# Two adaptively modulated gated attention layers with pooling, convolution and key selection

A Trainium2 kernel in raw Bass, and a series of changes to it. Each change is traced through the code, then its result is given.

SP streams weight slabs through a four-slot `raw` ring and modulation units through the four slots of `ada`. The Scalar engine rounds each slab to `whi`, the Vector engine makes the remainder `wlo`, and TensorE sums three products per chunk into two alternating PSUM banks `Z`. For the modulation vectors the Vector engine adds 16 units per piece into one half of `acc`, TensorE reduces that half over partitions into `O`, and GpSimd clears it for the piece after next. Each engine runs its own instruction stream, and counted semaphores such as `ada_done`, `ada_in`, `mod_sum`, `z_free` and `lo_done` order the streams.

## The inputs

The reference program's inputs, by name, type and shape:

~~~text
x: float32 [1, 256, 2048]
c: float32 [1, 2048]
norm_g: float32 [2, 2048]
ada_w: float32 [2, 2048, 6144]
ada_b: float32 [2, 6144]
w_out: float32 [2, 2048, 2048]
ev_w_in: float32 [1, 2048, 6144]
pool_w: float32 [1, 4, 256, 256]
pool_scale: float32 [1, 1024]
moba_qn: float32 [1, 128]
moba_kn: float32 [1, 128]
od_w_in: float32 [1, 2048, 7752]
dsa_qn: float32 [1, 128]
dsa_kn: float32 [1, 128]
conv_w: float32 [1, 31, 1024]
conv_b: float32 [1, 1024]
conv_ln_g: float32 [1, 1024]
conv_ln_b: float32 [1, 1024]
~~~

## The kernel

This version passes the check below. Parts that the changes do not touch are left out, as marked.

~~~python
from contextlib import ExitStack
import concourse.bass as bass
from concourse import mybir
F32 = mybir.dt.float32
F32R = mybir.dt.float32r
ALU = mybir.AluOpType
ACT = mybir.ActivationFunctionType
AX_X = mybir.AxisListType.X
P = 128
D_MODEL = 2048
SEQ = 256
HALF = D_MODEL // 2
KC = D_MODEL // P
HC = HALF // P
QT = SEQ // P
EPS = 1e-6
BIG = 2.56e32
NEG_INF = -1e30
DSA_SEL = SEQ // 4
IDX_HEADS = 8
IDX_DIM = 64
CONV_WIDTH = 31
PAD = CONV_WIDTH - 1
KEYS = P + SEQ
U0, Q0, V0, G0, O0 = 0, 8, 24, 32, 48
AB1, QI1, KW1, Q1, V1, G1, O1 = 64, 80, 84, 85, 101, 109, 125
N_SLABS = 141
AHEAD = 2
PIECE = 1024
UNITS = D_MODEL // P
PIECES = [(0, 0), (0, 1), (0, 2), (0, 3), (1, 0), (1, 1), (1, 2), (0, 4), (0, 5), (1, 3), (1, 4), (1, 5)]
PIECE_STEP = {4: 0, 5: 8, 6: 16, 7: 40, 8: 48, 9: 56, 10: 117, 11: 125}
SHIFT = {0: (0, 1), 1: (4, 5)}
SCALE = {0: (2, 3), 1: (6, 9)}
GATE = {0: 7, 1: 10}
C_C = 0
C_NORM = C_C + KC
C_ADAB = C_NORM + 2 * KC
C_PSC = C_ADAB + len(PIECES) * HC
C_QK = C_PSC + HC
C_CW = C_QK + 4
C_CB = C_CW + HC * CONV_WIDTH
C_LG = C_CB + HC
C_LB = C_LG + HC
N_PAR = C_LB + HC
def units_at(w):
    for piece, w0 in PIECE_STEP.items():
        if w0 <= w < w0 + UNITS // 2:
            return UNITS * piece + 2 * (w - w0)
    return None
def conv_plan():
    ops = [(2 * m + s, k) for m in range(HC // 2) for k in range(CONV_WIDTH) for s in range(2)]
    plan, n = {}, 0
    for w in range(68, 111):
        take = 8 if w <= 84 else 5 if w <= 100 else 2 if w <= 108 else 8
        plan[w] = ops[n:n + take]
        for j, _ in plan[w]:
            assert w > AB1 + 2 * j + 1
        n += take
    assert n >= len(ops)
    return plan
def build(nc, xT, params, pool_w, w_slabs, ada_units, x1_dram, outT):
    ctx = ExitStack()
    with ctx:
        def sb(name, shape, dt=F32):
            return ctx.enter_context(nc.sbuf_tensor(name, shape, dt))
        def sem(name):
            return ctx.enter_context(nc.semaphore(name))
# ... lines 69 to 77 left out
        X = sb("X", [P, KC, SEQ])
        V = sb("V", [P, QT, HALF])
        Y = sb("Y", [P, HC, SEQ])
        U = sb("U", [P, HC, PAD + SEQ])
        T = sb("T", [P, 2, SEQ])
        SG = sb("SG", [P, 2, SEQ])
        SP = sb("SP", [P, 2, KEYS])
        PTs = sb("PTs", [P, 2, KEYS])
        PD = sb("PD", [P, 2, QT, P])
        KD = sb("KD", [P, QT, P])
        D = sb("D", [P, KEYS])
        MK = sb("MK", [P, KEYS])
        DS = sb("DS", [P, 2, KEYS])
        ident = sb("ident", [P, P])
        ones = sb("ones", [P, P])
        QI = sb("QI", [P, IDX_HEADS // 2, SEQ])
        KW = sb("KW", [P, SEQ])
        KI = sb("KI", [P, SEQ])
# ... lines 96 to 110 left out
        psum = [ctx.enter_context(nc.psum_tensor(f"bank{i}", [P, 512], F32)) for i in range(8)]
        Z, S, PT, O, M, XB = psum[0:2], psum[2:4], psum[4], psum[5], psum[6], psum[7]
        PW = V[:].rearrange("p a (b c) -> p (a b) c", c=512).rearrange("p g (k n) -> p g k n", k=2)
# ... lines 114 to 121 left out
        z_free = [sem(f"z_free{i}") for i in range(2)]
        ada_done = sem("ada_done")
        acc_zero = sem("acc_zero")
        mod_sum = sem("mod_sum")
# ... lines 126 to 144 left out
        ghi_done, glo_done = sem("ghi_done"), sem("glo_done")
        gain_ready = sem("gain_ready")
        xr_in = [sem(f"xr_in{i}") for i in range(2)]
        store = [sem(f"store{i}") for i in range(4)]
        d_ready, pool_mm, pool_out = sem("d_ready"), sem("pool_mm"), sem("pool_out")
        vt_done, v_copied = sem("vt_done"), sem("v_copied")
        kdiag, kb_done, kmul = sem("kdiag"), sem("kb_done"), sem("kmul")
        ds_ready, scored, s_added, max_done = sem("ds_ready"), sem("scored"), sem("s_added"), sem("max_done")
        exp_done, pdiag, pt_done, pt_copied = sem("exp_done"), sem("pdiag"), sem("pt_done"), sem("pt_copied")
        pv_done, o_copied = sem("pv_done"), sem("o_copied")
        u_done = sem("u_done")
        wt_done, wi_ready = sem("wt_done"), sem("wi_ready")
        ki_in, cm_ready = sem("ki_in"), sem("cm_ready")
        logit, relu, score, mask_ready = sem("logit"), sem("relu"), sem("score"), sem("mask_ready")
        conv_seq = sem("conv_seq")
        mean_mm, ln_sub, ln_sq, var_mm = sem("mean_mm"), sem("ln_sub"), sem("ln_sq"), sem("var_mm")
        ln_mul, ln_act, ln_out = sem("ln_mul"), sem("ln_act"), sem("ln_out")
        N_TAPS = HC * CONV_WIDTH
        block = ctx.enter_context(nc.Block())
        def run(eng, w0, w1, step):
            with eng.Fori(0, (w1 - w0) // 2) as t:
                step(w0, t)
                step(w0 + 1, t)
            if (w1 - w0) % 2:
                step(w1 - 1, None)
        def now(w, t):
            return w if t is None else w + 2 * t
        def half_slot(w, half):
            return (2 * w + half) % 4
        def half_uses(w, half, t):
            n = (2 * w + half) // 4 + 1
            return n if t is None else n + t
        def x_written(eng, layer, count):
            last = (O0, O1)[layer] + count - 1
            for w in (last - 1, last):
                eng.wait_ge(z_free[w % 2], w // 2 + 2)
        def bank_uses(w, t):
            return w // 2 if t is None else w // 2 + t
        @block.sync
        def _(sp):
            sp.sem_inc(lo_done, 4)
            sp.sem_inc(ada_done, 4)
            sp.dma_start(par[:], params).then_inc(par_in, 16)
            sp.dma_start(X[:], xT).then_inc(x_in, 16)
            def load_units(n, t):
                for u in range(2):
                    slot = (n + u) % 4
                    unit = n + u if t is None else n + u + 4 * t
                    sp.wait_ge(ada_done, unit + 1)
                    sp.dma_start(ada[:, slot, :], ada_units[bass.ds(unit, 1)].rearrange("a p n -> p (a n)"))\
                      .then_inc(ada_in[slot], 16)
            def load_slab(w, t):
                for half in range(2):
                    slot = half_slot(w, half)
                    sp.wait_ge(lo_done, 2 * now(w, t) + half + 1)
                    sp.dma_start(raw[:, slot], w_slabs[bass.ds(now(w, t), 1), :, 8 * half:8 * half + 8, :]
                                 .rearrange("a p k n -> p (a k) n")).then_inc(raw_in[slot], 16)
            load_units(0, None)
            load_units(2, None)
            with sp.Fori(0, 11) as t:
                load_units(4, t)
                load_units(6, t)
            load_slab(0, None)
            load_slab(1, None)
            with sp.Fori(0, 4) as t:
                load_units(48, t)
                load_units(50, t)
            def step(w, t):
                load_slab(w + 2, t)
                if units_at(w) is not None:
                    load_units(units_at(w), t)
            for w0, w1 in ((0, 24), (24, 40), (40, 64), (64, 117), (117, 133), (133, N_SLABS - 2)):
                run(sp, w0, w1, step)
        @block.gpsimd
        def _(pool):
            n = [0]
            def own(ins):
                n[0] += 1
                ins.then_inc(pool_self, 1)
                pool.wait_ge(pool_self, n[0])
            pool.dma_start(PW, pool_w).then_inc(pw_in, 16)
            pool.memset(acc[:, 0, :], 0.0).then_inc(acc_zero, 1)
            pool.memset(acc[:, 1, :], 0.0).then_inc(acc_zero, 1)
            pool.memset(ones[:], 1.0).then_inc(const, 1)
            own(pool.memset(ident[:], 0.0))
            pool.affine_select(out=ident[:], in_=ident[:], compare_op=ALU.not_equal, fill=1.0, base=0,
                               pattern=[[-1, P]], channel_multiplier=1).then_inc(const, 1)
            pool.memset(U[:, :, 0:PAD], 0.0).then_inc(const, 1)
            pool.iota(rc[:], pattern=[[1, 16]], base=1, channel_multiplier=0,
# ... lines 234 to 239 left out
            def clear(piece):
                pool.wait_ge(mod_sum, piece - 1)
                pool.memset(acc[:, piece % 2, :], 0.0).then_inc(acc_zero, 1)
            def slopes(layer):
                mask = D if layer == 0 else MK
                for h in range(HC):
                    a = HC * layer + h
                    if a >= 2:
                        pool.wait_ge(s_added, a - 1)
                    pool.tensor_scalar(DS[:, a % 2, :], mask[:], 2.0 ** -(h + 1), None, ALU.mult)\
                        .then_inc(ds_ready, 1)
            def load_x(layer, m):
                src = xT if layer == 0 else x1_dram
                if m < 2:
                    pool.wait_ge(glo_done, KC * (layer + 1))
                else:
                    x_written(pool, layer, 4 * (m - 1))
                pool.dma_start(Y[:, 4 * (m % 2):4 * (m % 2) + 4, :], src[:, 4 * m:4 * m + 4, :])\
                    .then_inc(xr_in[m % 2], 16)
            def store_x(layer, m):
                x_written(pool, layer, 4 * (m + 1))
                pool.dma_start((x1_dram if layer == 0 else outT)[:, 4 * m:4 * m + 4, :],
                               X[:, 4 * m:4 * m + 4, :]).then_inc(store[m], 16)
            clear(2)
            clear(3)
            clear(4)
            clear(5)
            clear(6)
            slopes(0)
            pool.wait_ge(pv_done, HC)
            own(pool.memset(PTs[:, 0, :], 0.0))
            for c0, c1, q0 in ((0, P, 0), (P, KEYS, P)):
                pool.affine_select(out=PTs[:, 0, c0:c1], in_=PTs[:, 0, c0:c1], compare_op=ALU.is_ge,
                                   fill=NEG_INF, base=q0, pattern=[[-1, c1 - c0]],
                                   channel_multiplier=1).then_inc(cm_ready, 1)
            clear(7)
            load_x(0, 0)
            load_x(0, 1)
            clear(8)
            store_x(0, 0)
            load_x(0, 2)
            clear(9)
            store_x(0, 1)
            load_x(0, 3)
            store_x(0, 2)
            store_x(0, 3)
            clear(10)
            clear(11)
            pool.wait_ge(z_free[KW1 % 2], KW1 // 2 + 2)
            pool.dma_start(KI[IDX_DIM:2 * IDX_DIM, :], KW[0:IDX_DIM, :]).then_inc(ki_in, 16)
            pool.wait_ge(mask_ready, 1)
            slopes(1)
            for m in range(4):
                pool.wait_ge(store[m], 16)
            load_x(1, 0)
            load_x(1, 1)
            store_x(1, 0)
            load_x(1, 2)
            store_x(1, 1)
            load_x(1, 3)
            store_x(1, 2)
            store_x(1, 3)
            for m in range(4):
                pool.wait_ge(store[m], 32)
        @block.scalar
        def _(act):
            act.sem_inc(pe_half, 4)
            n = [0]
            def own(ins):
                n[0] += 1
                ins.then_inc(act_seq, 1)
                act.wait_ge(act_seq, n[0])
            def hi(w, t):
                for half in range(2):
                    slot = half_slot(w, half)
                    act.wait_ge(raw_in[slot], 16 * half_uses(w, half, t))
                    act.wait_ge(pe_half, 2 * now(w, t) + half + 1)
                    act.activation(whi[:, slot], raw[:, slot], ACT.Copy).then_inc(hi_done, 1)
            def product(w, t):
                act.wait_ge(pe_half, 2 * now(w, t) + 2 + 4)
            def root(i, cols):
                act.wait_ge(var_ready, i + 1)
                act.activation(st[:, 1, 0:cols], st[:, 0, 0:cols], ACT.Sqrt).then_inc(root_done, 1)
            def square_x(i, j):
                if i >= 2:
                    act.wait_ge(stat_done, i - 1)
                act.activation(T[:, i % 2, :], X[:, j, :], ACT.Square).then_inc(sq_done, 1)
            def make_h(layer):
                act.wait_ge(gain_ready, 2 * (layer + 1))
                for j in range(KC):
                    sh = SHIFT[layer][j // HC] * HC + j % HC
                    act.wait_ge(xr_done, KC * layer + j + 1)
                    act.activation(X[:, j, :], X[:, j, :], ACT.Identity, bias=mod[:, sh:sh + 1],
                                   scale=hgain[:, j:j + 1]).then_inc(h_done, 1)
                    act.wait_ge(h_done, KC * layer + j + 1)
                    act.activation(hhi[:, j, :], X[:, j, :], ACT.Copy).then_inc(hhi_done, 1)
            def step_u(w, t):
                hi(w + AHEAD, t)
                product(w, t)
                act.activation(U[:, bass.ds(now(w, t) - U0, 1), PAD:PAD + SEQ].rearrange("p a t -> p (a t)"),
                               Z[w % 2][:, 0:SEQ], ACT.Copy).then_inc(z_free[w % 2], 1)
            def step_qk(w, t, q0, kind, layer):
                hi(w + AHEAD, t)
                product(w, t)
                gain = qgain[:, layer:layer + 1] if kind == "q" else 1.0
                act.activation(X[:, bass.ds(now(w, t) - q0, 1), :].rearrange("p a t -> p (a t)"),
                               Z[w % 2][:, 0:SEQ], ACT.Copy, scale=gain)
                act.activation(T[:, w % 2, :], Z[w % 2][:, 0:SEQ], ACT.Square).then_inc(z_free[w % 2], 1)
            def evict_v(w):
                product(w, None)
                act.activation(T[:, w % 2, :], Z[w % 2][:, 0:SEQ], ACT.Copy).then_inc(z_free[w % 2], 1)
            def tanh_gate(w, t, g0, layer):
                product(w, t)
                i = KC * layer + now(w, t) - g0
                if t is not None or i >= 2:
                    act.wait_ge(gated, i - 1)
                act.activation(T[:, w % 2, :], Z[w % 2][:, 0:SEQ], ACT.Tanh, scale=0.5).then_inc(tanh_done, 1)
            def round_gated(w, t, g0, layer):
                c = now(w, t) - g0
                act.wait_ge(gated, KC * layer + c + 1)
                act.activation(ghi[:, bass.ds(c, 1), :].rearrange("p a t -> p (a t)"), SG[:, w % 2, :],
                               ACT.Copy).then_inc(ghi_done, 1)
            def step_g(w, t, g0, layer):
                hi(w + AHEAD, t)
                tanh_gate(w, t, g0, layer)
                round_gated(w - 1, t, g0, layer)
            def attend(layer, i):
                if 0 <= i < HC:
                    a = HC * layer + i
# ... lines 369 to 383 left out
            def pool_evict(g):
                act.wait_ge(pool_mm, g + 1)
                for o in range(2):
                    j = 2 * g + o
                    act.activation(Y[:, j, :], PT[:, o * SEQ:(o + 1) * SEQ], ACT.Copy,
                                   scale=par[:, C_PSC + j:C_PSC + j + 1]).then_inc(pool_out, 1)
# ... lines 390 to 412 left out
            run(act, 18, V0, lambda w, t: step_qk(w, t, Q0, "k", 0))
            for w in range(V0, G0 + 5):
                hi(w + AHEAD, None)
                if w < G0:
                    evict_v(w)
                else:
                    tanh_gate(w, None, G0, 0)
                if w == V0:
                    pool_evict(3)
                    root(1, 2 * KC)
                attend(0, w - V0 - 3)
                if w > G0:
                    round_gated(w - 1, None, G0, 0)
            step_g(37, None, G0, 0)
            run(act, 38, O0, lambda w, t: step_g(w, t, G0, 0))
            def step_o0(w, t):
                hi(w + AHEAD, t)
                j = now(w, t) - O0 - 1
                act.wait_ge(z_free[(w - 1) % 2], bank_uses(w - 1, t) + 2)
                act.wait_ge(stat_done, KC + j - 1)
                act.activation(T[:, (w - 1) % 2, :], X[:, bass.ds(j, 1), :].rearrange("p a t -> p (a t)"),
                               ACT.Square).then_inc(sq_done, 1)
            round_gated(O0 - 1, None, G0, 0)
            hi(O0 + AHEAD, None)
            step_o0(49, None)
            run(act, 50, AB1, step_o0)
            act.wait_ge(z_free[(AB1 - 1) % 2], (AB1 - 1) // 2 + 2)
            act.wait_ge(stat_done, 2 * KC - 2)
            act.activation(T[:, 1, :], X[:, KC - 1, :], ACT.Square).then_inc(sq_done, 1)
            root(2, QT)
            make_h(1)
            def step_ab(w, t):
                hi(w + AHEAD, t)
                product(w, t)
                pair = (w - AB1) // 2
                if w % 2 == 0:
                    if t is not None or pair > 0:
                        act.wait_ge(u_done, pair if t is None else pair + t)
                    act.activation(T[:, 0, :], Z[0][:, 0:SEQ], ACT.Copy, scale=0.5).then_inc(z_free[0], 1)
                else:
                    act.activation(T[:, 1, :], Z[1][:, 0:SEQ], ACT.Tanh, scale=0.5).then_inc(z_free[1], 1)
            step_ab(64, None)
            step_ab(65, None)
            run(act, 66, QI1, step_ab)
            def step_qi(w, t):
                hi(w + AHEAD, t)
                product(w, t)
                act.activation(QI[:, bass.ds(now(w, t) - QI1, 1), :].rearrange("p a t -> p (a t)"),
                               Z[w % 2][:, 0:SEQ], ACT.Copy).then_inc(z_free[w % 2], 1)
            run(act, QI1, KW1, step_qi)
            hi(KW1 + AHEAD, None)
            product(KW1, None)
# ... lines 465 to 499 left out
            round_gated(O1 - 1, None, G1, 1)
            hi(O1 + AHEAD, None)
            run(act, O1 + 1, N_SLABS - AHEAD, lambda w, t: hi(w + AHEAD, t))
        @block.tensor
        def _(pe):
            for b in range(2):
                pe.sem_inc(z_free[b], 1)
            mm = nc.tensor.matmul
            def slab(w, t, ahi, alo, each=None):
                out = Z[w % 2][:, 0:SEQ]
                pe.wait_ge(z_free[w % 2], bank_uses(w, t) + 1)
                for half in range(2):
                    s = half_slot(w, half)
                    pe.wait_ge(lo_done, 2 * now(w, t) + half + 1 + 4)
                    for k in range(8):
                        c = 8 * half + k
                        if each is not None:
                            pe.wait_ge(hlo_done, each + c + 1)
                        mm(out, whi[:, s, k, :], ahi[:, c, :], start=(c == 0), stop=False)
                        mm(out, whi[:, s, k, :], alo[:, c, :], start=False, stop=False)
                        last = mm(out, wlo[:, s, k, :], ahi[:, c, :], start=False, stop=(c == KC - 1))
                    last.then_inc(pe_half, 1)
            def slab_h(w, t):
                slab(w, t, hhi, hlo)
            def slab_g(w, t):
                slab(w, t, ghi, glo)
            def sum_squares(slot, first, last):
                for q in range(QT):
                    ins = mm(M[:, q:q + 1], T[:, slot, q * P:(q + 1) * P], ones[:, 0:1],
                             start=(first and q == 0), stop=last, skip_group_check=True)
                return ins
            def x_stat(i, slot=None, runtime=None):
                pe.wait_ge(sq_done, (i if runtime is None else runtime) + 1)
                sum_squares(i % 2, i % KC == 0, i % KC == KC - 1).then_inc(stat_done, 1)
            def spread_token(i):
                pe.wait_ge(diag_ready, i + 1)
                for q in range(QT):
                    ins = mm(XB[:, q * P:(q + 1) * P], ones[:], KD[:, q, :], start=True, stop=True)
                ins.then_inc(spread, 1)
            def reduce_piece(p):
                pe.wait_ge(ada_done, UNITS * (p + 1) + 4)
                if p >= 1:
                    pe.wait_ge(mod_done, p)
                if p >= 7:
                    pe.wait_ge(o_copied, HC if p < 10 else 2 * HC)
                for j in range(HC):
                    ins = mm(O[:, j:j + 1], acc[:, p % 2, j * P:(j + 1) * P], ones[:, 0:1],
                             start=True, stop=True)
                ins.then_inc(mod_sum, 1)
            def qk_stats(w, t, q0):
                pe.wait_ge(z_free[w % 2], bank_uses(w, t) + 2)
                for q in range(QT):
                    ins = mm(M[:, bass.ds(q * KC + now(w, t) - q0, 1)], T[:, w % 2, q * P:(q + 1) * P],
                             ones[:, 0:1], start=True, stop=True)
                ins.then_inc(qk_stat, 1)
            def pool_product(g):
                pe.wait_ge(d_ready, g + 1)
                if g:
                    pe.wait_ge(pool_out, 2 * g)
                for o in range(2):
                    for k in range(2):
                        ins = mm(PT[:, o * SEQ:(o + 1) * SEQ], PW[:, g, k, o * P:(o + 1) * P],
                                 Y[:, 2 * g + k, :], start=(k == 0), stop=(k == 1))
                ins.then_inc(pool_mm, 1)
            def turn_v(w, layer, v0):
                pe.wait_ge(z_free[w % 2], w // 2 + 2)
                n = HC * layer + w - v0
                if n:
                    pe.wait_ge(v_copied, n)
                for q in range(QT):
                    ins = nc.tensor.transpose(XB[:, q * P:(q + 1) * P], T[:, w % 2, q * P:(q + 1) * P], ident[:])
                ins.then_inc(vt_done, 1)
            def attend(layer, i):
                if 0 <= i + 1 < HC:
                    a = HC * layer + i + 1
                    pe.wait_ge(kdiag, a + 1)
                    if a:
                        pe.wait_ge(kmul, a)
                    for q in range(QT):
                        ins = mm(M[:, q * P:(q + 1) * P], ones[:], KD[:, q, :], start=True, stop=True)
                    ins.then_inc(kb_done, 1)
# ... lines 581 to 632 left out
            def slab_stat(q0):
                def step(w, t):
                    slab_h(w, t)
                    qk_stats(w - 1, t, q0)
                return step
            slab_h(8, None)
            reduce_piece(4)
# ... lines 640 to 649 left out
            run(pe, 18, V0, slab_stat(Q0))
            for w in range(V0, G0 + 5):
                slab_h(w, None)
                if w == V0:
                    qk_stats(w - 1, None, Q0)
                    reduce_piece(6)
                    pool_product(3)
                elif w <= G0:
                    turn_v(w - 1, 0, V0)
                attend(0, w - V0 - 3)
# ... lines 660 to 669 left out
            def slab_x(w, t):
                slab_g(w, t)
                x_stat(KC + w - O0 - 2, runtime=KC + now(w, t) - O0 - 2)
# ... lines 673 to 675 left out
            slab_x(57, None)
            run(pe, 58, AB1, slab_x)
            reduce_piece(9)
            x_stat(2 * KC - 2)
# ... lines 680 to 708 left out
                if w == 112:
                    spread_token(2)
                if w == 113:
                    pe.wait_ge(ln_sq, 1)
                    for j in range(HC):
                        for q in range(QT):
                            ins = mm(M[:, q:q + 1], U[:, j, q * P:(q + 1) * P], ones[:, 0:1],
                                     start=(j == 0 and q == 0), stop=(j == HC - 1), skip_group_check=True)
                    ins.then_inc(var_mm, 1)
                if w == 114:
                    spread_token(3)
            run(pe, 117, O1, slab_h)
            pe.wait_ge(glo_done, 2 * KC)
            slab_g(125, None)
            reduce_piece(10)
            run(pe, 126, 133, slab_g)
            slab_g(133, None)
            reduce_piece(11)
            run(pe, 134, N_SLABS, slab_g)
        @block.vector
        def _(dve):
            n = [0]
            def seq(ins):
                n[0] += 1
                ins.then_inc(dve_seq, 1)
            def settle():
                dve.wait_ge(dve_seq, n[0])
            def lo(w, t):
                for half in range(2):
                    s = half_slot(w, half)
                    dve.wait_ge(hi_done, 2 * now(w, t) + half + 1)
                    dve.tensor_tensor(wlo[:, s], raw[:, s], whi[:, s].bitcast(F32), ALU.subtract)\
                        .then_inc(lo_done, 1)
            def add_units(first, count, t):
                for u in range(count):
                    unit = first + u if t is None else first + u + 4 * t
                    slot, p = (first + u) % 4, first // UNITS
                    uses = (first + u) // 4 + 1
                    k = unit - UNITS * p
                    dve.wait_ge(ada_in[slot], 16 * (uses if t is None else uses + t))
                    dve.wait_ge(ada_done, unit + 4)
                    dve.scalar_tensor_tensor(acc[:, p % 2, :], ada[:, slot, :], cact[:, bass.ds(k, 1)],
                                             acc[:, p % 2, :], ALU.mult, ALU.add).then_inc(ada_done, 1)
            def units(w, t):
                if units_at(w) is not None:
                    if t is None and units_at(w) % UNITS == 0:
                        dve.wait_ge(acc_zero, units_at(w) // UNITS + 1)
                    add_units(units_at(w), 2, t)
            def keep_piece(p):
                dve.wait_ge(mod_sum, p + 1)
                dve.tensor_tensor(mod[:, p * HC:(p + 1) * HC], O[:, 0:HC],
                                  par[:, C_ADAB + p * HC:C_ADAB + (p + 1) * HC], ALU.add).then_inc(mod_done, 1)
            def make_gain(layer):
                for half, p in enumerate(SCALE[layer]):
                    dve.wait_ge(mod_done, p + 1)
                    g = C_NORM + KC * layer + HC * half
                    dve.scalar_tensor_tensor(hgain[:, HC * half:HC * (half + 1)],
                                             mod[:, p * HC:(p + 1) * HC], 1.0, par[:, g:g + HC],
                                             ALU.add, ALU.mult).then_inc(gain_ready, 1)
            def rsqrt(i, cols, src, count):
                a, s, r, y = (st[:, k, 0:cols] for k in (0, 1, 2, 3))
                dve.tensor_scalar(a, src, 1.0 / count, EPS, ALU.mult, ALU.add).then_inc(var_ready, 1)
                dve.wait_ge(root_done, i + 1)
                seq(dve.reciprocal(r, s))
                settle()
                seq(dve.tensor_tensor(y, r, r, ALU.mult))
                settle()
                seq(dve.scalar_tensor_tensor(st[:, 4, 0:cols], y, -0.5, a, ALU.mult, ALU.mult))
                settle()
                seq(dve.scalar_tensor_tensor(rr[:, 0:cols], st[:, 4, 0:cols], 1.5, r, ALU.add, ALU.mult))
                settle()
            def token_diag(src):
                for q in range(QT):
                    ins = dve.tensor_scalar(KD[:, q, :], ident[:], src[:, q:q + 1], None, ALU.mult)
                ins.then_inc(diag_ready, 1)
            def scale_x(layer):
                dve.wait_ge(spread, layer + 1)
                if layer:
                    x_written(dve, 0, KC)
                for j in range(KC):
                    if layer and j % 4 == 0:
                        dve.wait_ge(store[j // 4], 16)
                    dve.tensor_tensor(X[:, j, :], X[:, j, :], XB[:, 0:SEQ], ALU.mult).then_inc(xr_done, 1)
            def split_h(layer):
                for j in range(KC):
                    dve.wait_ge(hhi_done, KC * layer + j + 1)
                    dve.tensor_tensor(hlo[:, j, :], X[:, j, :], hhi[:, j, :].bitcast(F32), ALU.subtract)\
                        .then_inc(hlo_done, 1)
            def flat(ap):
                return ap.rearrange("p a t -> p (a t)")
            def gate(w, t, g0, layer):
                i = KC * layer + now(w, t) - g0
# ... lines 801 to 804 left out
                dve.scalar_tensor_tensor(SG[:, w % 2, :], T[:, w % 2, :], 1.0, Z[w % 2][:, 0:SEQ],
                                         ALU.add, ALU.mult).then_inc(z_free[w % 2], 1)
                if src is X and t is None:
                    dve.wait_ge(o_copied, i + 1 - HC * (1 + layer) if layer == 0 else HC + (w - g0) + 1)
                dve.wait_ge(z_free[w % 2], bank_uses(w, t) + 2)
                dve.scalar_tensor_tensor(SG[:, w % 2, :], flat(src[:, bass.ds(j, 1), :]), factor,
                                         SG[:, w % 2, :], ALU.mult, ALU.mult).then_inc(gated, 1)
            def split_gated(w, t, g0, layer):
                c = now(w, t) - g0
                dve.wait_ge(ghi_done, KC * layer + c + 1)
                dve.tensor_tensor(flat(glo[:, bass.ds(c, 1), :]), SG[:, w % 2, :],
                                  flat(ghi[:, bass.ds(c, 1), :]).bitcast(F32), ALU.subtract)\
                    .then_inc(glo_done, 1)
            def add_x(w, t, o0, layer):
                j = now(w, t) - o0
                in_seg = (w - o0) % HC
                dve.wait_ge(pe_half, 2 * now(w, t) + 2 + 4)
                gcol = GATE[layer] * HC
                y = in_seg if t is None else in_seg + 2 * t
                dve.scalar_tensor_tensor(flat(X[:, bass.ds(j, 1), :]), Z[w % 2][:, 0:SEQ],
                                         mod[:, bass.ds(gcol + j, 1)], flat(Y[:, bass.ds(y, 1), :]),
                                         ALU.mult, ALU.add).then_inc(z_free[w % 2], 1)
# ... lines 827 to 851 left out
            def copy_v(nv, layer):
                h = nv - HC * layer
                dve.wait_ge(vt_done, nv + 1)
                dve.tensor_copy(V[:, :, h * P:(h + 1) * P], XB[:, 0:SEQ].rearrange("p (a b) -> p a b", a=QT))\
                    .then_inc(v_copied, 1)
# ... lines 857 to 895 left out
            def a0(layer, i):
                return HC * layer + i
            def divide(layer, i):
                if 0 <= i < HC:
                    a = HC * layer + i
                    dve.wait_ge(exp_done, 2 * (a + 1))
                    seq(dve.reciprocal(rl[:, i % 2, :], ls[:, i % 2, :]))
                    settle()
                    for q in range(QT):
                        ins = dve.tensor_scalar(PD[:, i % 2, q, :], ident[:], rl[:, i % 2, q:q + 1], None, ALU.mult)
                    ins.then_inc(pdiag, 1)
# ... lines 907 to 930 left out
            for p in range(4):
                dve.wait_ge(acc_zero, p + 1)
                if p == 3:
                    lo(0, None)
                    lo(1, None)
                with dve.Fori(0, UNITS // 4) as t:
                    add_units(UNITS * p, 4, t)
                if p:
                    keep_piece(p - 1)
# ... lines 940 to 947 left out
            def plain(w, t):
                lo(w + AHEAD, t)
                units(w, t)
# ... lines 951 to 966 left out
            run(dve, 18, V0, plain)
            for w in range(V0, G0 + 5):
                plain(w, None)
                if w == V0:
                    keep_piece(6)
                    dve.wait_ge(qk_stat, 2 * HC)
                    rsqrt(1, 2 * KC, M[:, 0:2 * KC], P)
                if V0 < w <= G0:
                    copy_v(w - 1 - V0, 0)
                attend(0, w - V0 - 3)
                if w > G0:
                    split_gated(w - 1, None, G0, 0)
                if w >= G0:
                    gate(w, None, G0, 0)
                divide(0, w - V0 - 3)
            def step_g(g0, layer):
                def step(w, t):
                    plain(w, t)
                    split_gated(w - 1, t, g0, layer)
                    gate(w, t, g0, layer)
                return step
            for w in range(37, 42):
                step_g(G0, 0)(w, None)
            run(dve, 42, O0, step_g(G0, 0))
            def step_o(o0, layer):
                def step(w, t):
                    plain(w, t)
                    add_x(w, t, o0, layer)
                return step
            def output(layer, o0, g0, p):
                last = N_SLABS - AHEAD
                def head(w):
                    if w < last:
                        lo(w + AHEAD, None)
                    units(w, None)
# ... lines 1002 to 1007 left out
                for half in range(2):
# ... lines 1009 to 1021 left out
                    else:
                        for w in range(w0 + 4, w0 + HC):
                            head(w)
                            add_x(w, None, o0, layer)
            output(0, O0, G0, 7)
            keep_piece(9)
            make_gain(1)
# ... lines 1029 to 1032 left out
            split_h(1)
            for w in range(AB1, 117):
                plain(w, None)
                if w < QI1 and w % 2:
                    j = (w - AB1) // 2
                    dve.wait_ge(z_free[1], w // 2 + 2)
                    dve.wait_ge(z_free[0], w // 2 + 2)
# ... lines 1040 to 1088 left out
                if w == 112:
# ... lines 1090 to 1092 left out
                    settle()
                    dve.sem_inc(ln_sub, 1)
                if w == 113:
                    dve.wait_ge(var_mm, 1)
# ... lines 1097 to 1117 left out
def kernel(**inputs):
# ... lines 1119 to 1121 left out
    def slabs(w):
        k, n = w.shape
        return w.reshape(k // P, P, n // P, P).transpose(2, 1, 0, 3)
    def cols(v):
        return v.reshape(-1, P).T
    od = inputs["od_w_in"][0]
    q, k, v = od[:, 0:HALF], od[:, HALF:2 * HALF], od[:, 2 * HALF:3 * HALF]
# ... lines 1129 to 1136 left out
    w_slabs = np.concatenate([slabs(inputs["ev_w_in"][0]), slabs(inputs["w_out"][0]), ab, slabs(qi), slabs(kw),
                              slabs(q), slabs(k), slabs(v), slabs(g), slabs(inputs["w_out"][1])])
    ada = inputs["ada_w"].reshape(2, UNITS, P, 6, PIECE).transpose(0, 3, 1, 2, 4)
    ada_units = np.stack([ada[l, p] for l, p in PIECES]).reshape(len(PIECES) * UNITS, P, PIECE)
    ada_b = inputs["ada_b"].reshape(2, 6, HC, P)
    params = np.concatenate(
# ... lines 1143 to 1156 left out
    args = [nc.dram_tensor(name, a.shape, F32, kind="ExternalInput").ap() for name, a in arrays.items()]
    args.append(nc.dram_tensor("x1_dram", (P, KC, SEQ), F32, kind="Internal").ap())
    args.append(nc.dram_tensor("outT", (P, KC, SEQ), F32, kind="ExternalOutput").ap())
    build(nc, *args)
    r = run_bass_kernel_spmd(nc, [arrays], core_ids=[0])
    outT = r.results[0]["outT"]
    return np.ascontiguousarray(outT.transpose(1, 0, 2).reshape(D_MODEL, SEQ).T)[None]
~~~

## The check

Each version is built for the chip and then run in the instruction-level simulator with its race detector on. The run must end, and the outputs must be finite and agree with the reference within bounds. A version can fail by a data race (a PSUM bank conflict among them), a semaphore race, a deadlock, NaN or inf, wrong values, a read of memory that it has not written, or a refusal by the build. The simulator fills memory that was never written with NaN and refuses most reads of bytes that still belong to an earlier tile.

## Change 1, to the kernel above

~~~diff
--- before.py
+++ after.py
@@ -183,14 +183,14 @@
         @block.sync
         def _(sp):
             sp.sem_inc(lo_done, 4)
-            sp.sem_inc(ada_done, 4)
             sp.dma_start(par[:], params).then_inc(par_in, 16)
             sp.dma_start(X[:], xT).then_inc(x_in, 16)
             def load_units(n, t):
                 for u in range(2):
                     slot = (n + u) % 4
                     unit = n + u if t is None else n + u + 4 * t
-                    sp.wait_ge(ada_done, unit + 1)
+                    if t is not None or n + u >= 4:
+                        sp.wait_ge(ada_done, unit - 3)
                     sp.dma_start(ada[:, slot, :], ada_units[bass.ds(unit, 1)].rearrange("a p n -> p (a n)"))\
                       .then_inc(ada_in[slot], 16)
             def load_slab(w, t):
@@ -537,7 +537,7 @@
                     ins = mm(XB[:, q * P:(q + 1) * P], ones[:], KD[:, q, :], start=True, stop=True)
                 ins.then_inc(spread, 1)
             def reduce_piece(p):
-                pe.wait_ge(ada_done, UNITS * (p + 1) + 4)
+                pe.wait_ge(ada_done, UNITS * (p + 1))
                 if p >= 1:
                     pe.wait_ge(mod_done, p)
                 if p >= 7:
@@ -746,7 +746,7 @@
                     uses = (first + u) // 4 + 1
                     k = unit - UNITS * p
                     dve.wait_ge(ada_in[slot], 16 * (uses if t is None else uses + t))
-                    dve.wait_ge(ada_done, unit + 4)
+                    dve.wait_ge(ada_done, unit)
                     dve.scalar_tensor_tensor(acc[:, p % 2, :], ada[:, slot, :], cact[:, bass.ds(k, 1)],
                                              acc[:, p % 2, :], ALU.mult, ALU.add).then_inc(ada_done, 1)
             def units(w, t):
~~~

The change removes `sp.sem_inc(ada_done, 4)`, lowers the printed waits on `ada_done` in `load_units`, `reduce_piece` and `add_units` by four, and skips the wait for the first four loads. Two things are to be checked: whether each reuse of `ada[:, slot, :]` in `load_units` still follows the add that read it, and whether the waits in `add_units` and `reduce_piece` still require every earlier add into `acc`.

With the initial 4 gone, `ada_done` equals the number of completed adds in `add_units`. Units 0 to 3 go into slots 0 to 3, which hold nothing yet, so they need no wait. From unit 4 on, `sp.wait_ge(ada_done, unit - 3)` asks for the adds of units 0 to unit - 4, and unit - 4 is the one that last filled the slot. Unit 4 waits for 1 and unit 63 for 60. A slot thus has at most one load in flight, and `ada_in[slot]` at 32 means its second load.

`dve.wait_ge(ada_done, unit)` requires exactly the `unit` earlier adds, so the running sum in `acc` is complete before it is read again; unit 0 passes at 0. With `UNITS` = 16, `reduce_piece(p)` waits for 16 * (p + 1): 16 for piece 0 and 192 for piece 11, each the number of adds through that piece's last unit. Add u needs load u, which from unit 4 on needs add u - 4, so the chain always points backwards and advances.

Verdict: it passes the check.

Result: the version passed the check.

## Change 2, on top of change 1

~~~diff
--- before.py
+++ after.py
@@ -746,7 +746,7 @@
                     uses = (first + u) // 4 + 1
                     k = unit - UNITS * p
                     dve.wait_ge(ada_in[slot], 16 * (uses if t is None else uses + t))
-                    dve.wait_ge(ada_done, unit)
+                    dve.wait_ge(ada_done, unit + 4)
                     dve.scalar_tensor_tensor(acc[:, p % 2, :], ada[:, slot, :], cact[:, bass.ds(k, 1)],
                                              acc[:, p % 2, :], ALU.mult, ALU.add).then_inc(ada_done, 1)
             def units(w, t):
~~~

The change raises the Vector engine's wait on `ada_done` in `add_units` from `unit` to `unit + 4`, in a version where `ada_done` starts at zero. Two things are to be checked: whether `ada_done` can reach the value that `add_units` awaits before the add of that unit, and whether the loads that `load_units` issues under its own `ada_done` wait supply every `ada_in[slot]` count that `add_units` needs.

In the version it starts from, `ada_done` begins at 0 and rises by the `.then_inc(ada_done, 1)` on each add. The first trip of `add_units(UNITS * p, 4, t)` with p = 0 has unit 0, and the Vector engine now waits for `ada_done` to reach 4 before that add. The increments that could make it 4 belong to the adds of units 0 to 3, and all of these stand behind the wait in the same instruction stream. For any unit u the wait asks u + 4, while only u adds come before it.

`load_units(0, None)` and `load_units(2, None)` issue units 0 to 3 without a wait, so `ada_in[0]` reaches 16 and unit 0's data is there. SP then stops at unit 4, which needs `ada_done >= 1`. `reduce_piece(0)` needs 16, so `mod_sum` stays 0 and GpSimd's `clear(2)` waits for 1. The Vector engine waits for its own later adds, SP waits for the Vector engine, and nothing can move.

Verdict: it deadlocks.

Result: the version deadlocked.

~~~text
DeadlockException: Deadlock detected!
simulate(): machine quiescent with 53 timeline(s) still parked — deadlock:
  core 0 I-10673: parked on SemWait { wait: SyncWait { sync_type: semaphore, id: 116, ant_name: Some("ada_done"), wait_mode: sem_ge_reg, wait_value: None, wait_reg: Some("SP_tmp_66") }, receive_overhead_ns: 0 }
  core 0 I-10843: parked on SemWait { wait: SyncWait { sync_type: semaphore, id: 116, ant_name: Some("ada_done"), wait_mode: sem_ge_reg, wait_value: None, wait_reg: Some("DVE_tmp_7566") }, receive_overhead_ns: 11 }
  core 0 I-2318: parked on DeviceAcquire { device: Engine { engine: PE, component: WAIT_STAGE }, role: OTHER, parts: DeviceParts { mask: 65535, mode: 0 } }
[cut]
~~~

## Change 3, to the kernel above

~~~diff
--- before.py
+++ after.py
@@ -537,7 +537,7 @@
                     ins = mm(XB[:, q * P:(q + 1) * P], ones[:], KD[:, q, :], start=True, stop=True)
                 ins.then_inc(spread, 1)
             def reduce_piece(p):
-                pe.wait_ge(ada_done, UNITS * (p + 1) + 4)
+                pe.wait_ge(ada_done, UNITS * (p + 1))
                 if p >= 1:
                     pe.wait_ge(mod_done, p)
                 if p >= 7:
~~~

The change lowers the TensorE wait on `ada_done` in `reduce_piece` from `UNITS * (p + 1) + 4` to `UNITS * (p + 1)`, with `sp.sem_inc(ada_done, 4)` left in place. Two things are to be checked: whether all `UNITS` adds into `acc[:, p % 2, :]` have completed before the matmuls read it, and whether `mod_sum` lets `clear` zero that half of `acc` only after its last add.

`ada_done` starts at 4 through `sp.sem_inc(ada_done, 4)` and gains 1 per add. A wait for `UNITS * (p + 1)` is therefore met after 16p + 12 adds, four short of the piece. For pieces 1 to 3 `mod_done >= p` still covers this, because `keep_piece(p - 1)` follows piece p's adds in the Vector loop. The call for piece 0 stands in the lines left out.

For p = 4 that help is absent: `mod_done >= 4` counts `keep_piece(3)`, which stands ahead of piece 4's adds in the Vector engine's stream. The wait for 80 means 76 adds, units 0 to 75. The preceding `slab_h(8, None)` waits for `lo(8)`, but `plain` at step 6 issues `lo(8)` ahead of units 76 and 77, and units 78 and 79 come a step later. The eight matmuls thus read `acc[:, 0, :]` while units 76 to 79 may still be writing it.

The last matmul raises `mod_sum` to 5, which is what `clear(6)` awaits. That memset could zero the half before its last add, a second fault, but it is reached only after the unordered matmul read.

Verdict: it fails with a data race.

Result: the version failed with a data race.

~~~text
RaceCondition: Single-core race (core 0)
READ(acc) without proper synchronization with prior op WRITE(acc) which is DVE instruction #148, but this READ is only synchronized with DVE instructions through #143.
Prior Instruction I-7928 : DVE TensorScalarPtr out=[dt.float32@acc_set:[[2048, 128], [1, 1024]]] in=[dt.float32@ada_set+2048:[[4096, 128], [1, 1024]], dt.float32@cact_set:R[DVE_tmp_7933][[16, 128], [1, 1]], dt.float32@acc_set:[[2048, 128], [1, 1024]]] op0=AluOpType.mult reverse0=False op1=AluOpType.add reverse1=False apply_transpose=False is_tensor_scalar_addr=False is_scalar_tensor_tensor=True is_tensor_tensor_scan=False negate_second_output=False  update:S[ada_done]++1
[cut]
~~~
